# A change to a kernel

A Trainium2 kernel in Tile for eight cores. Each change is traced through the code before it is run; then its result is given, and at the end why.

## The inputs

From the reference program:

~~~python
D_MODEL = 1024
BATCH = 1
SEQ = 512
DEPTH = 1
MLA_HEADS = 8
MLA_Q_LORA = 256
MLA_KV_LORA = 256
MLA_NOPE = 64
MLA_ROPE = 32
MLA_V = 64
ROPE_THETA = 10000.0
DIL_PAIRS = ((128, 1), (512, 4), (2048, 16))
DIL_GROUPS = 3
DIL_HEADS_PER_GROUP = 4
DIL_HEAD_DIM = 128
DIL_HEADS = DIL_GROUPS * DIL_HEADS_PER_GROUP
MEM_LEN = 256
MEM_HEADS = 4
MEM_HEAD_DIM = 128
D_FF = 2816
N_BRANCHES = 3
Q_BLOCK = 128
EPS = 1e-5
ALPHA = (2 * DEPTH) ** 0.25
BETA = (8 * DEPTH) ** -0.25
MLA_OUT = MLA_HEADS * MLA_V
DIL_OUT = DIL_HEADS_PER_GROUP * DIL_HEAD_DIM
DIL_QKV = 3 * DIL_HEADS * DIL_HEAD_DIM
MEM_OUT = MEM_HEADS * MEM_HEAD_DIM
GATE_COLS = N_BRANCHES * D_MODEL
IN_SPLITS = (MLA_Q_LORA, MLA_KV_LORA, MLA_ROPE, DIL_QKV, MEM_OUT, GATE_COLS)
IN_COLS = MLA_Q_LORA + MLA_KV_LORA + MLA_ROPE + DIL_QKV + MEM_OUT + GATE_COLS
kernel_name = "hybrid_gated_mla_dilated_mem_encoder"
_first_inputs = setup_float32
_narrow_inputs = setup_float32
~~~

The reference program's inputs, by name, type and shape, before any split over the cores:

~~~text
x: bfloat16 [1, 512, 1024]
mem: bfloat16 [1, 256, 1024]
w_in: bfloat16 [1, 1024, 8736]
mla_q_norm: bfloat16 [1, 256]
mla_kv_norm: bfloat16 [1, 256]
w_uq: bfloat16 [1, 256, 768]
w_ukv: bfloat16 [1, 256, 1024]
w_mem_kv: bfloat16 [1, 1024, 1024]
w_br_mla: bfloat16 [1, 512, 1024]
w_br_dil: bfloat16 [1, 512, 1024]
w_br_mem: bfloat16 [1, 512, 1024]
w_o: bfloat16 [1, 1024, 1024]
ffn1_w_gate: bfloat16 [1, 1024, 2816]
ffn1_w_up: bfloat16 [1, 1024, 2816]
ffn1_w_down: bfloat16 [1, 2816, 1024]
ffn2_w_gate: bfloat16 [1, 1024, 2816]
ffn2_w_up: bfloat16 [1, 1024, 2816]
ffn2_w_down: bfloat16 [1, 2816, 1024]
ln1_g: bfloat16 [1, 1024]
ln1_b: bfloat16 [1, 1024]
ln2_g: bfloat16 [1, 1024]
ln2_b: bfloat16 [1, 1024]
ln3_g: bfloat16 [1, 1024]
ln3_b: bfloat16 [1, 1024]
~~~

## The kernel

This version passes the check below.

~~~python
import contextlib
import numpy as np
import ml_dtypes
import concourse.bass as bass
from concourse.replica_groups import get_hbm_peer
from concourse import mybir
BF = mybir.dt.bfloat16
F32, FR = mybir.dt.float32, mybir.dt.float32r
I32 = mybir.dt.int32
AF = mybir.ActivationFunctionType
OP = mybir.AluOpType
AX = mybir.AxisListType
GROUPS = [list(range(8))]
ALPHA = 2.0 ** 0.25
EPS = 1e-5
CORE = ("core_a", "core_b", "hbm")
def input_shard_spec():
    return {
        "ffn1_w_gate": (None, None, CORE),
        "ffn1_w_up": (None, None, CORE),
        "ffn1_w_down": (None, CORE, None),
        "ffn2_w_gate": (None, None, CORE),
        "ffn2_w_up": (None, None, CORE),
        "ffn2_w_down": (None, CORE, None),
        "w_uq": (None, None, CORE),
        "w_ukv": (None, None, CORE),
    }
def _rope():
    pos = np.arange(512, dtype=np.float32)
    inv = (1.0 / (10000.0 ** (np.arange(0, 32, 2, dtype=np.float32) / 32))).astype(np.float32)
    ang = pos[:, None] * inv[None, :]
    cos, sin = np.cos(ang).T, np.sin(ang).T
    return np.concatenate([cos, cos, -sin, sin], 0).astype(np.float32)
def _tables():
    cs = _rope()
    order = np.array([8 * j + r for r in range(8) for j in range(64)])
    scale = np.float32(96.0 ** -0.5)
    tq = (cs[:, order] * scale).astype(np.float32)
    kown = np.stack([cs[:, [8 * j + r for j in range(64)]] for r in range(8)]).astype(np.float32)
    lmat = np.zeros((128, 64), np.float32)
    for k in range(64):
        for m in range(64):
            if k % 32 == m % 32:
                lmat[64 + k, m] = 1.0
    tok = np.array([8 * j + b + 4 * u for b in range(2) for u in range(2) for j in range(32)])
    dist = np.zeros((2, 128, 1152), np.float32)
    for s in range(2):
        key = np.array([256 * x + 8 * j + r for x in (-1, 0, 1) for r in range(8) for j in range(32)])
        d0 = np.abs(tok[:, None] + 2 * s - key[None]).astype(np.float32)
        key = np.array([[256 * x + 8 * j + b + 4 * u for x in (-1, 0, 1) for u in range(2) for j in range(32)] for b in range(2) for _ in range(64)])
        d1 = np.abs(tok[:, None] - key).astype(np.float32)
        dist[s, :, 0:768] = np.where(d0 <= 64, d0, 1e30)
        dist[s, :, 768:960] = np.where((d1 <= 256) & (d1 % 4 == 0), d1, 1e30)
        dist[s, :, 960:1152] = np.where((d1 <= 1024) & (d1 % 16 == 0), d1, 1e30)
    sl = (2.0 ** (-8.0 * np.arange(1, 13, dtype=np.float32) / 12)).reshape(3, 4)
    slopes = np.zeros((8, 128, 4), np.float32)
    for c in range(8):
        slopes[c, :, 0:3] = -sl[:, c // 2][None]
        slopes[c, 64 * (c % 2):64 * (c % 2) + 64, 3] = 0.5
    return tq, kown, lmat, dist.astype(ml_dtypes.bfloat16), slopes
def kernel(tc, ins, outs):
    nc = tc.nc
    V, S, G, PE, SP = nc.vector, nc.scalar, nc.gpsimd, nc.tensor, nc.sync
    out = outs[0]
    tq, kown, lmat, dist, slopes = _tables()
    tq_d = nc.inline_tensor(tq, name="tq_tab")
    kown_d = nc.inline_tensor(kown, name="kown_tab")
    lmat_d = nc.inline_tensor(lmat, name="lmat_tab")
    dist_d = nc.inline_tensor(dist, name="dist_tab")
    slopes_d = nc.inline_tensor(slopes, name="slopes_tab")
    consts_d = nc.inline_tensor(np.eye(128, dtype=np.float32).astype(ml_dtypes.bfloat16), name="consts_tab")
    SYNC = mybir.DependencyInfo(mybir.DependencyClass.Sync, mybir.DependencyReason.DATA)
    with contextlib.ExitStack() as es:
        W = es.enter_context(tc.sbuf_pool(name="wts", bufs=1))
        A = es.enter_context(tc.sbuf_pool(name="acts", bufs=1))
        T = es.enter_context(tc.sbuf_pool(name="tmp", bufs=2))
        P = es.enter_context(tc.psum_pool(name="ps", bufs=1))
        es.enter_context(tc.manual_schedule())
        def mmp(shape=(128, 512), dt=F32, name="mm"):
            return P.tile(list(shape), dt, name=name, tag="mm", bufs=4)
        def accp(shape=(128, 512), dt=F32, name="acc"):
            return P.tile(list(shape), dt, name=name, tag="acc", bufs=2)
        def tpp(shape=(128, 1024), dt=BF, name="tp"):
            return P.tile(list(shape), dt, name=name, tag="tp", bufs=1)
        def stp(shape=(128, 512), dt=F32, name="st"):
            return P.tile(list(shape), dt, name=name, tag="st", bufs=1)
        def mm(o, lhsT, rhs, start, stop, **k):
            return PE.matmul(o, lhsT=lhsT, rhs=rhs, start=start, stop=stop, **k)
        def evac(eng, o, i, scale=None):
            if eng == "V":
                if scale is None:
                    return V.tensor_copy(o, i)
                return V.tensor_scalar(out=o, in0=i, scalar1=scale, scalar2=None, op0=OP.mult)
            if scale is None:
                return S.copy(o, i)
            return S.activation(o, i, AF.Copy, scale=scale)
        wsrc = W.tile([128, 512], BF, name="wsrc")
        V.memset(wsrc[:], 1.0)
        epst = W.tile([128, 1], F32, name="epst")
        V.memset(epst[:], EPS)
        def preload(func):
            d = T.tile([128, 1], F32, name="preload")
            S.activation(d[:], epst[:], func)
        def warm(n, cols=512):
            ps = mmp(name="warm")
            for i in range(n):
                mm(ps[:, :cols], wsrc[:, 0:128], wsrc[:, :cols], True, True)
        hold = []
        def load(o, i, **k):
            d = SP.dma_start(out=o, in_=i, **k)
            while hold:
                tc.add_manual_dep(d.ins, hold.pop().ins.name, SYNC)
            return d
        kp = "(k p) f -> p k f"
        x_nat = W.tile([128, 4, 1024], BF, name="x_nat", tag="xw")
        xv = ins["x"][0].rearrange("(t p) d -> p t d", p=128)
        wg1 = W.tile([128, 8, 352], BF, name="wg1", tag="wg")
        wu1 = W.tile([128, 8, 352], BF, name="wu1", tag="wu")
        cst = W.tile([128, 3, 128], BF, name="cst")
        ident, ones_d, ones_c = (cst[:, i, :] for i in range(3))
        load(cst[:, 0, :], consts_d[:])
        G.memset(ones_d, 1 / 1024.0)
        G.memset(ones_c, 1 / 256.0)
        load(x_nat[:, 0, :], xv[:, 0, :])
        load(x_nat[:, 1, :], xv[:, 1, :])
        for k in range(2):
            load(wg1[:, 4 * k:4 * k + 4, :], ins["ffn1_w_gate"][0].rearrange(kp, k=8)[:, 4 * k:4 * k + 4, :])
        for k in range(2):
            load(wu1[:, 4 * k:4 * k + 4, :], ins["ffn1_w_up"][0].rearrange(kp, k=8)[:, 4 * k:4 * k + 4, :])
        load(x_nat[:, 2:4, :], xv[:, 2:4, :])
        pid = SP.partition_id()
        head = pid // 2
        half = pid % 2
        pid_v = V.partition_id()
        half_v = pid_v % 2
        srcs_g = (G.partition_id() // 2) % 2
        def load_down(i):
            wd = W.tile([128, 3, 1024], BF, name=f"wd{i}", tag="wd")
            src = ins[f"ffn{i}_w_down"][0]
            load(wd[:, 0:2, :], src[0:256, :].rearrange("(m p) d -> p m d", p=128))
            load(wd[0:96, 2, :], src[256:352, :])
            return wd
        wd1 = load_down(1)
        eyer = W.tile([128, 128], FR, name="eyer")
        lnt = W.tile([128, 6, 8], BF, name="lnt")
        ln_nat = W.tile([48, 128], BF, name="ln_nat")
        win = ins["w_in"][0].rearrange("(k p) c -> p k c", k=8)
        wdA, wdB, wdC = ([W.tile([128, 2, 4, 128], BF, name=f"wd{s}{i}", tag=f"wd{s}{i}") for i in range(n)] for s, n in (("A", 6), ("B", 2), ("C", 4)))
        hw = ins["w_in"][0].rearrange("(s k p) c -> p s k c", s=2, k=4)
        dilh = hw[:, :, :, 544:5152].rearrange("p s k (g h c) -> p s k g h c", g=9, h=4)
        mqh = hw[:, :, :, 5152:5664].rearrange("p s k (h c) -> p s k h c", h=4)
        memh = ins["w_mem_kv"][0].rearrange("(s k p) (t h c) -> p s k t h c", s=2, k=4, t=2, h=4)
        def load_half(t, i, src):
            load(t[i][:, bass.ds(half, 1)].unsqueeze(3), src)
        def load_dil(t, i, *gs):
            for n, g in enumerate(gs):
                load_half(t, i + n, dilh[:, bass.ds(half, 1), :, g, bass.ds(head, 1), :])
        def wk(t, i, dt):
            return t[i][:, dt // 4, dt % 4, :]
        rs_in = [A.tile([128, 8, 8, 32], BF, name=f"rsin{h}") for h in range(2)]
        rs_out = [A.tile([128, 8, 8, 32], BF, name=f"rsout{h}") for h in range(2)]
        h1own = A.tile([128, 2, 8, 32], BF, name="h1own")
        h1all = A.tile([128, 2, 8, 8, 32], BF, name="h1all")
        CH = ((0, 32), (32, 64))
        h2own = [A.tile([128, 8, b - a], BF, name=f"h2own{a}") for a, b in CH]
        h2all = h1all
        h1flat = h1all[:].rearrange("p h r d j -> p (h r d j)")
        split = lambda t: [t[:].rearrange("p s d j -> p (s d j)")[:, 1024 * i:1024 * i + 1024].rearrange("p (s d j) -> p s d j", s=8, d=4) for i in range(2)]
        c_own = A.tile([128, 5, 64], BF, name="c_own")
        c_all = A.tile([128, 8, 5, 64], BF, name="c_all")
        g_in = [A.tile([128, 8, 3, 32], BF, name=f"g_in{c}") for c in range(2)]
        g_all = [A.tile([128, 8, 3, 32], BF, name=f"g_all{c}") for c in range(2)]
        x_in = [A.tile([128, 8, 3, 32], BF, name=f"x_in{c}") for c in range(2)]
        x_all = [A.tile([128, 8, 3, 32], BF, name=f"x_all{c}") for c in range(2)]
        for c in range(2):
            G.memset(x_in[c][:], 0.0)
        f_in = [A.tile([128, 256], BF, name=f"f_in{a}") for a, b in CH]
        f_all = [h1flat[:, 2048 * c:2048 * c + 2048].rearrange("p (r f) -> p r f", r=8) for c in range(2)]
        km_own = A.tile([128, 2, 128], BF, name="km_own")
        km_rem = A.tile([128, 2, 128], BF, name="km_rem")
        shared = [km_rem[:], *[t[:] for t in wdA + wdB + wdC]] + [t[:] for t in rs_out] + [h1all[:], c_all[:]] + [t[:] for t in g_all + x_all]
        cc = es.enter_context(tc.collective(replica_groups=GROUPS, shared_outs=shared, sems=30))
        sems = list(cc.sems)
        def xchg(o, i, acquire=None, **kw):
            sem = sems.pop(0)
            inc = cc.remote_dma_broadcast_einops(o, i, remote_sem=sem, **kw)
            cc.wait_inc(sem, inc, acquire=[o if acquire is None else acquire])
        def pair(pieces, acquire, sources):
            sem, sent = sems.pop(0), sems.pop(0)
            for arm in tc.SwitchCoreId([mybir.EngineType.Pool], n=128):
                peer = get_hbm_peer(arm.pa)
                inc = loc = 0
                for o, i in pieces(arm.logical % 2):
                    cc.remote_dma(o, i, remote_sem=sem, local_sem=sent, pid=peer.peer_pid, routing_id=peer.peer_routing_id, dma_engine_mask=peer.peer_dma_mask)
                    inc += bin(peer.peer_dma_mask).count("1")
            cc.wait_inc(sent, inc, acquire_for_writing=sources)
            cc.wait_inc(sem, inc, acquire=acquire)
        def share(ts):
            pair(lambda h: [(t[:, h], t[:, h]) for t in ts], [t[:] for t in ts], [t[:] for t in ts])
        load_dil(wdA, 0, 3, 6, 0, 1, 2)
        load_half(wdA, 5, mqh[:, bass.ds(half, 1), :, bass.ds(head, 1), :])
        for i in range(3):
            for k, nm in enumerate("gb"):
                load(ln_nat[16 * i + 8 * k:16 * i + 8 * k + 8, :], ins[f"ln{i + 1}_{nm}"][0].rearrange("(k p) -> k p", k=8))
        xT = W.tile([128, 8, 2, 8, 32], BF, name="xT", tag="xtw")
        def transpose_x(t, hs=(0, 1)):
            for h in hs:
                tp = P.tile([128, 4, 16, 8], BF, name="tpx", tag=("acc", "tp", "st", "acc")[2 * (t % 2) + h], bufs=(2, 1, 1, 2)[2 * (t % 2) + h])
                for d in range(4):
                    PE.transpose(tp[:, d], x_nat[:, t, 128 * (4 * h + d):128 * (4 * h + d) + 128], ident)
                evac("VS"[(h + t) % 2], xT[:, 4 * h:4 * h + 4, t // 2, :, 16 * (t % 2):16 * (t % 2) + 16].rearrange("p d r j -> p d j r"), tp[:])
        class Ffn:
            def __init__(f, n, rhs, wg, wu, wd, rin, rout):
                f.n, f.rhs, f.w, f.wd, f.rin, f.rout = n, rhs, (wg, wu), wd, rin, rout
                f.hT = T.tile([128, 3, 8 * n], BF, name="hT")
                f.vv = []
            def gates(f, parts=((0, 4, (0, 1, 2)), (4, 8, (0, 1, 2)))):
                f.ps = [mmp((128, 2, 8 * f.n)) for _ in range(3)]
                for d0, d1, ms in parts:
                    for m in ms:
                        k = 128 if m < 2 else 96
                        for dt in range(d0, d1):
                            mm(f.ps[m][:k, 0, :], f.w[0][:, dt, 128 * m:128 * m + k], f.rhs(dt), dt == 0, dt == 7)
                for m in range(3):
                    k = 128 if m < 2 else 96
                    th = T.tile([128, 8 * f.n], F32, name="th")
                    S.activation(th[:k], f.ps[m][:k, 0, :], AF.Tanh, scale=0.5)
                    vv = T.tile([128, 8 * f.n], F32, name="vv", bufs=3)
                    V.scalar_tensor_tensor(out=vv[:k], in0=th[:k], scalar=1.0, in1=f.ps[m][:k, 0, :], op0=OP.add, op1=OP.mult)
                    f.vv.append(vv)
            def up(f, m, act=True):
                k = 128 if m < 2 else 96
                ps = f.ps[m]
                for dt in range(8):
                    mm(ps[:k, 1, :], f.w[1][:, dt, 128 * m:128 * m + k], f.rhs(dt), dt == 0, dt == 7)
                if act:
                    f.act(m)
            def up_all(f):
                for d0 in (0, 4):
                    for m in range(3):
                        k = 128 if m < 2 else 96
                        for dt in range(d0, d0 + 4):
                            mm(f.ps[m][:k, 1, :], f.w[1][:, dt, 128 * m:128 * m + k], f.rhs(dt), dt == 0, dt == 7)
                for m in range(3):
                    f.act(m)
            def act(f, m):
                k = 128 if m < 2 else 96
                V.tensor_tensor(out=f.hT[:k, m, :], in0=f.vv[m][:k], in1=f.ps[m][:k, 1, :], op=OP.mult)
            def down(f, engs, mids={}):
                def part(ps, c, o, ms):
                    for m in ms:
                        k = 128 if m < 2 else 96
                        mm(ps[:, o, :, :], f.wd[:k, m, 128 * c:128 * c + 128], f.hT[:k, m, :], m == 0, m == 2)
                first = [mmp((128, 2, 8, f.n)) for _ in range(2)]
                for i in range(2):
                    part(first[i], 2 * i, 0, (0, 1))
                if -1 in mids:
                    mids[-1]()
                per = 8 // len(f.rin)
                for i, (e, d, n) in enumerate(zip(engs, (0, 2, 4, 6, 7), (2, 2, 2, 1, 1))):
                    ps = first[i] if i < 2 else mmp((128, n, 8, f.n))
                    for o in range(n):
                        part(ps, d + o, o, (2,) if i < 2 and o == 0 else (0, 1, 2))
                    h, d0 = d // per, d % per
                    last = evac(e, f.rin[h][:, :, d0:d0 + n, :], ps[:].rearrange("p d r j -> p r d j"), scale=0.25)
                    if d0 + n == per:
                        xchg(f.rout[h], f.rin[h], rearrange="R p S d j -> S p R d j")
                    if i in mids:
                        mids[i]()
                return last
        def rs_start(res, nd=8, pool=None):
            acc = (pool or accp)((128, nd, 32))
            mm(acc[:], eyer[:], res, True, False)
            return acc
        def rs_sum(acc, rout, start=False):
            for r in range(8):
                mm(acc[:], ident, rout[:, r], start and r == 0, r == 7)
        def rs_tree(rout, res):
            t4 = T.tile([128, 4, 8, 32], F32, name="t4", tag="sb", bufs=1)
            y = T.tile([128, 8, 32], F32, name="yt", bufs=1)
            def half(eng, d):
                for o, a, b in ((t4[:, :, d], rout[:, 0:4, d], rout[:, 4:8, d]), (t4[:, 0:2, d], t4[:, 0:2, d], t4[:, 2:4, d]), (t4[:, 0, d], t4[:, 0, d], t4[:, 1, d])):
                    eng.tensor_tensor(out=o, in0=a, in1=b, op=OP.add)
            def last():
                V.tensor_tensor(out=y[:], in0=res, in1=t4[:, 0], op=OP.add)
            return y, half, last
        class Ln:
            def __init__(f, idx, pieces=1):
                f.idx, f.n, f.np = idx, 32, 0
                f.t1 = T.tile([128, 8, 32], F32, name="ln_t1")
                f.ysq = T.tile([128, 8, 32], BF, name="ysq")
                f.ybf = T.tile([128, 8, 32], BF, name="ybf")
                f.nd = 8 // pieces
            def add(f, y, psum=True, eng=V):
                sl = slice(f.nd * f.np, f.nd * f.np + f.nd)
                f.np += 1
                f.y = y
                if psum:
                    V.tensor_copy(f.t1[:, sl], y)
                    f.y, y = f.t1[:], f.t1[:, sl]
                S.activation(f.ysq[:, sl], y, AF.Square)
                eng.tensor_copy(f.ybf[:, sl], y)
            def stats(f):
                f.st = stp((128, 2, f.n))
                for k, src in enumerate((f.ybf, f.ysq)):
                    for dt in range(8):
                        mm(f.st[:, k, :], ones_d, src[:, dt, :], dt == 0, dt == 7)
            def finish(f, outv):
                f.part1()
                f.part2()
                f.scale()
                return f.shift(outv)
            def part1(f, pool=False):
                n = f.n
                var = T.tile([128, n], F32, name="var")
                musq = T.tile([128, n], F32, name="musq")
                f.rstd = T.tile([128, n], F32, name="rstd")
                if not pool:
                    S.activation(musq[:], f.st[:, 0, :], AF.Square)
                    V.tensor_tensor(out=f.t1[:], in0=f.y, in1=f.bc(f.st[:, 0, :]), op=OP.subtract)
                    V.scalar_tensor_tensor(out=var[:], in0=f.st[:, 1, :], scalar=EPS, in1=musq[:], op0=OP.add, op1=OP.subtract)
                    S.activation(f.rstd[:], var[:], AF.Sqrt)
                    V.tensor_tensor(out=f.t1[:], in0=f.t1[:], in1=f.gb(0), op=OP.mult)
                    return
                mean = T.tile([128, n], F32, name="meansb")
                V.tensor_copy(mean[:], f.st[:, 0, :])
                V.tensor_tensor(out=musq[:], in0=mean[:], in1=mean[:], op=OP.mult)
                halves = ((V, slice(0, 4)), (G, slice(4, 8)))
                for eng, sl in halves:
                    eng.tensor_tensor(out=f.t1[:, sl], in0=f.y[:, sl], in1=f.bc(mean[:])[:, sl], op=OP.subtract)
                V.scalar_tensor_tensor(out=var[:], in0=f.st[:, 1, :], scalar=EPS, in1=musq[:], op0=OP.add, op1=OP.subtract)
                S.activation(f.rstd[:], var[:], AF.Sqrt)
                for eng, sl in halves:
                    eng.tensor_tensor(out=f.t1[:, sl], in0=f.t1[:, sl], in1=f.gb(0)[:, sl], op=OP.mult)
            def part2(f):
                V.reciprocal(f.rstd[:], f.rstd[:])
            def bc(f, a):
                return a.unsqueeze(1).to_broadcast([128, 8, f.n])
            def gb(f, k):
                return lnt[:, 2 * f.idx + k, :].unsqueeze(2).to_broadcast([128, 8, f.n])
            def scale(f, sl=slice(0, 8), eng=V):
                eng.tensor_tensor(out=f.t1[:, sl], in0=f.t1[:, sl], in1=f.bc(f.rstd[:])[:, sl], op=OP.mult)
            def shift(f, outv, sl=slice(0, 8), eng=V):
                return eng.tensor_tensor(out=outv, in0=f.t1[:, sl], in1=f.gb(1)[:, sl], op=OP.add)
            def copy32(f, out32):
                G.tensor_tensor(out=f.t1[:], in0=f.t1[:], in1=f.gb(1), op=OP.add)
                G.tensor_scalar(out=out32, in0=f.t1[:], scalar1=ALPHA, scalar2=None, op0=OP.mult)
        class LnTok:
            def __init__(f):
                f.ysq = T.tile([128, 8, 32], BF, name="ysq")
                f.ybf = T.tile([128, 8, 32], BF, name="ybf")
                f.tp = tpp((128, 2, 128))
                f.st = stp((128, 2, 32))
                f.stt = T.tile([128, 2, 32], F32, name="stt")
            def add(f, d0, ys):
                nd = ys[0].shape[1]
                n = len(ys)
                for i in range(n):
                    sl = slice(d0 + nd * i, d0 + nd * i + nd)
                    V.tensor_copy(f.ybf[:, sl], ys[i][:])
                    S.activation(f.ysq[:, sl], ys[i][:], AF.Square)
            def stats(f):
                for k, src in enumerate((f.ybf, f.ysq)):
                    for dt in range(8):
                        mm(f.st[:, k, :], ones_d, src[:, dt, :], dt == 0, dt == 7)
                for dt in range(8):
                    q, e = dt // 2, dt % 2
                    PE.transpose(f.tp[32 * q:32 * q + 32, e, :], f.ybf[:, dt, :], ident)
            def part1(f):
                nv = T.tile([128, 1], F32, name="nvar")
                f.rstd = T.tile([128, 1], F32, name="rstd1")
                f.t1 = T.tile([128, 256], F32, name="ln_t1")
                V.transpose(out=f.stt[:].rearrange("p k t -> p (k t)"), in_=f.st[:].rearrange("p k t -> p (k t)"))
                m = f.stt[:, 0, 0:1]
                V.scalar_tensor_tensor(out=nv[:], in0=m, scalar=m, in1=f.stt[:, 1, 0:1], op0=OP.mult, op1=OP.subtract)
                S.activation(f.rstd[:], nv[:], AF.Sqrt, bias=epst[:], scale=-1.0)
                V.scalar_tensor_tensor(out=f.t1[:], in0=f.tp[:].rearrange("p a b -> p (a b)"), scalar=m, in1=gbt[:, 0, :], op0=OP.subtract, op1=OP.mult)
                V.reciprocal(f.rstd[:], f.rstd[:])
            def store(f, c, q0, nq):
                ps = slice(32 * q0, 32 * (q0 + nq))
                i = V.scalar_tensor_tensor(out=f_in[c][ps], in0=f.t1[ps], scalar=f.rstd[ps, 0:1], in1=gbt[ps, 1, :], op0=OP.mult, op1=OP.add)
                f.send(c, q0, nq)
                return i
            def send(f, c, q0, nq):
                ps = slice(32 * q0, 32 * (q0 + nq))
                xchg(f_all[c][ps], f_in[c][ps], repeat="R t f -> S t R f")
            def out(f, c, q0, nq):
                load(ov[c, q0:q0 + nq], f_all[c][32 * q0:32 * (q0 + nq)])
        ov = out[0].rearrange("(h j r) (q d) -> h q j r d", h=2, r=8, q=4)
        gbt = W.tile([128, 2, 256], BF, name="gbt")
        h1f = A.tile([128, 8, 64], FR, name="h1f")
        h2f = [A.tile([128, 8, b - a], FR, name=f"h2f{a}") for a, b in CH]
        xoT = A.tile([128, 8, 64], FR, name="xoT")
        warm(5)
        for h in range(2):
            transpose_x(0, (h,))
            transpose_x(1, (h,))
        fA = Ffn(32, lambda dt: xT[:, dt, 0], wg1, wu1, wd1, [rs_in[0][:]], [rs_out[0][:]])
        fA.gates(((0, 4, (0, 1)), (4, 8, (0, 1)), (0, 8, (2,))))
        fA.up_all()
        transpose_x(2)
        transpose_x(3)
        rsA = fA.down("VSVVS")
        share(wdA)
        hold.append(rsA)
        load_dil(wdB, 0, 4, 5)
        share(wdB)
        for h in range(2):
            V.tensor_scalar(out=xoT[:, :, 32 * h:32 * h + 32], in0=xT[:, :, h, bass.ds(pid_v, 1), :].rearrange("p d r j -> p d (r j)"), scalar1=ALPHA, scalar2=None, op0=OP.mult)
        fB = Ffn(32, lambda dt: xT[:, dt, 1], wg1, wu1, wd1, [rs_in[1][:]], [rs_out[1][:]])
        fB.gates()
        preload(AF.Sqrt)
        accA = accp((128, 8, 32))
        rs_sum(accA, rs_out[0][:], True)
        yA = T.tile([128, 8, 32], F32, name="yt", bufs=1)
        V.tensor_tensor(out=yA[:], in0=xoT[:, :, 0:32], in1=accA[:], op=OP.add)
        lnA = Ln(0)
        lnA.add(yA[:], psum=False)
        tp = tpp((128, 48))
        PE.transpose(tp[:], ln_nat[:], ident[0:48, 0:48])
        V.tensor_copy(lnt[:].rearrange("p a k -> p (a k)"), tp[:])
        V.tensor_copy(eyer[:], ident)
        fB.up(0)
        lnA.stats()
        lnA.part1()
        fB.up(1)
        lnA.part2()
        lnA.scale()
        fB.up(2)
        h1A = lnA.shift(h1own[:, 0])
        xchg(h1all[:, 0], h1own[:, 0], repeat="R p d j -> S p R d j")
        lnA.copy32(h1f[:, :, 0:32])
        rsB = fB.down("SVSVS")
        accB = rs_start(xoT[:, :, 32:64])
        cng = W.tile([128, 4], BF, name="cng")
        load(cng[:, 0:2], ins["mla_q_norm"][0].rearrange("(k p) -> p k", p=128), allow_slow_non_contiguous=True)
        load(cng[:, 2:4], ins["mla_kv_norm"][0].rearrange("(k p) -> p k", p=128), allow_slow_non_contiguous=True)
        kcs = W.tile([128, 64], F32, name="kcs")
        load(kcs[64:128, :], kown_d[bass.ds(pid, 1), :, :])
        lm = W.tile([128, 64], F32, name="lm")
        load(lm[64:128, :], lmat_d[64:128, :])
        mem_nat = A.tile([128, 1024], BF, name="mem_nat")
        load(mem_nat[:], ins["mem"][0][bass.ds(half * 128, 128), :])
        wc = W.tile([128, 8, 576], BF, name="wc", tag="cw")
        load(wc[:, 0:4, 0:544], win[:, 0:4, 0:544])
        hold.append(h1A)
        load(wc[:, 4:8, 0:544], win[:, 4:8, 0:544])
        hold.append(rsB)
        tqs = W.tile([128, 512], F32, name="tqs")
        wgt = W.tile([128, 8, 384], BF, name="wgt")
        for k in range(2):
            load(wgt[:, 4 * k:4 * k + 4], win[:, 4 * k:4 * k + 4, 5664:8736].rearrange("p k (r c) -> p k r c", r=8)[:, :, bass.ds(pid, 1), :])
        load_dil(wdC, 0, 7, 8)
        for t in range(2):
            load_half(wdC, 2 + t, memh[:, bass.ds(half, 1), :, t, bass.ds(head, 1), :])
        h1sel = A.tile([128, 2, 8, 2, 2, 32], BF, name="h1sel", tag="hs")
        qT = A.tile([128, 4, 2, 2, 64], BF, name="qT")
        kT = A.tile([128, 2, 2, 2, 2, 32], BF, name="kT")
        kv0T = A.tile([128, 2, 2, 256], BF, name="kv0T")
        v0 = A.tile([128, 4, 128], BF, name="v0")
        v12 = A.tile([128, 2, 2, 128], BF, name="v12")
        def select(hf):
            hv = h1all[:, hf].rearrange("p (u s b) d j -> p u s b d j", u=2, s=2)
            for u in range(2):
                V.tensor_copy(h1sel[:, :, :, hf, u, :], hv[:, u, bass.ds(half_v, 1), :, :, :].rearrange("p s b d j -> p (s b) d j"))
        def proj_kv0(hf, eng):
            pk = mmp((128, 2, 256))
            for k in range(2):
                for dt in range(8):
                    mm(pk[:, k, :], wk(wdA, k, dt), h1all[:, hf, :, dt, :], dt == 0, dt == 7)
            evac(eng, kv0T[:, :, hf, :], pk[:])
        def proj_q(hf, pq, q):
            for dt in range(8):
                mm(pq[:, q, :], wk(wdA, 2 + q, dt), h1sel[:, :, dt, hf].rearrange("p b u j -> p b (u j)"), dt == 0, dt == 7)
        def evac_q(hf, pq, eng):
            evac(eng, qT[:, :, hf], pq[:].rearrange("p q (b f) -> p q b f", b=2), scale=128.0 ** -0.5)
        def proj_k(hf, eng):
            pk = mmp((128, 2, 128))
            for g in range(2):
                for dt in range(8):
                    mm(pk[:, g, :], wk(wdB, g, dt), h1sel[:, :, dt, hf].rearrange("p b u j -> p b (u j)"), dt == 0, dt == 7)
            evac(eng, kT[:, :, :, hf].rearrange("p q b u j -> p q b (u j)"), pk[:].rearrange("p q (b f) -> p q b f", b=2))
        def gate_mm(pg, hf, b, d0):
            for dt in range(d0, d0 + 4):
                mm(pg[:], wgt[:, dt, 128 * b:128 * b + 128], h1all[:, hf, :, dt, :], dt == 0, dt == 7)
        def gate_act(pg, hf, b):
            return lambda: S.activation(g_in[hf][:, :, b, :], pg[:], AF.Tanh, scale=0.5)
        def proj_gate(hf, b):
            pg = mmp((128, 8, 32))
            gate_mm(pg, hf, b, 0)
            gate_mm(pg, hf, b, 4)
            return gate_act(pg, hf, b)
        def send_g(hf, b0=0, b1=3):
            sl = slice(b0, b1)
            xchg(g_all[hf][:, :, sl], g_in[hf][:, :, sl], rearrange="R p S b j -> S p R b j")
        select(0)
        proj_kv0(0, "S")
        pq = mmp((128, 4, 128))
        proj_q(0, pq, 0)
        rs_sum(accB, rs_out[1][:])
        lnB = Ln(0)
        lnB.add(accB[:])
        proj_q(0, pq, 1)
        proj_q(0, pq, 2)
        lnB.stats()
        h1B = lnB.finish(h1own[:, 1])
        proj_q(0, pq, 3)
        evac_q(0, pq, "S")
        proj_k(0, "S")
        xchg(h1all[:, 1], h1own[:, 1], repeat="R p d j -> S p R d j")
        G.tensor_copy(wc[:, :, 544:560], wc[:, :, 528:544])
        G.tensor_copy(wc[:, :, 560:576], wc[:, :, 512:528])
        G.memset(tqs[0:64, :], 96.0 ** -0.5)
        share(wdC)
        lnB.copy32(h1f[:, :, 32:64])
        memT = A.tile([128, 8, 128], BF, name="memT")
        for h in range(2):
            tp = P.tile([128, 4, 128], BF, name="tpm", tag="mm", bufs=4)
            for d in range(4):
                PE.transpose(tp[:, d, :], mem_nat[:, 128 * (4 * h + d):128 * (4 * h + d) + 128], ident)
            evac("SV"[h], memT[:, 4 * h:4 * h + 4, :], tp[:])
        pg1 = mmp((128, 8, 32))
        gate_mm(pg1, 0, 1, 0)
        pc = stp((128, 5, 64))
        for t in range(5):
            k = 128 if t < 4 else 64
            o = pc[:, t, :] if t < 4 else pc[64:128, t, :]
            for dt in range(8):
                mm(o, wc[:, dt, 128 * t:128 * t + k], h1own[:, :, dt, :], dt == 0, dt == 7)
        c32 = A.tile([128, 4, 64], F32, name="c32")
        csq = A.tile([128, 4, 64], BF, name="csq")
        S.activation(csq[:], pc[:, 0:4, :], AF.Square)
        kt = A.tile([128, 64], F32, name="kt")
        V.tensor_tensor(out=kt[64:128, :], in0=pc[64:128, 4, :], in1=kcs[64:128, :], op=OP.mult)
        V.tensor_tensor(out=c32[:], in0=pc[:, 0:4, :], in1=cng[:].unsqueeze(2).to_broadcast([128, 4, 64]), op=OP.mult)
        pg0 = mmp((128, 8, 32))
        gate_mm(pg0, 0, 0, 0)
        pst = mmp((128, 3, 64))
        for q in range(2):
            for t in range(2):
                mm(pst[:, q, :], ones_c, csq[:, 2 * q + t, :], t == 0, t == 1)
        mm(pst[64:128, 2, :], lm[64:128, :], kt[64:128, :], True, True)
        gate_mm(pg0, 0, 0, 4)
        ga = [gate_act(pg0, 0, 0)]
        crs = A.tile([128, 128], F32, name="crs")
        S.activation(crs[:].rearrange("p (q j) -> p q j", q=2), pst[:, 0:2, :], AF.Sqrt, bias=epst[:])
        S.copy(c_own[64:128, 4, :], pst[64:128, 2, :])
        xchg(c_all[64:128, :, 4, :], c_own[64:128, 4, :], repeat="R p j -> S p R j")
        V.reciprocal(crs[:], crs[:])
        for q in range(2):
            cd = V.tensor_tensor(out=c_own[:, 2 * q:2 * q + 2, :], in0=c32[:, 2 * q:2 * q + 2, :],
                                 in1=crs[:, 64 * q:64 * q + 64].unsqueeze(1).to_broadcast([128, 2, 64]), op=OP.mult)
        xchg(c_all[:, :, 0:4, :], c_own[:, 0:4, :], repeat="R p t j -> S p R t j")
        hold.append(h1B)
        wuq = W.tile([128, 2, 128], BF, name="wuq")
        load(wuq[:, :, 0:96], ins["w_uq"][0].rearrange("(k p) c -> p k c", p=128))
        wukv = W.tile([128, 2, 128], BF, name="wukv")
        load(wukv[:], ins["w_ukv"][0].rearrange("(k p) c -> p k c", p=128))
        load(tqs[64:128, :], tq_d[:])
        hold.append(cd)
        slp = W.tile([128, 4], F32, name="slp")
        load(slp[:], slopes_d[bass.ds(pid, 1), :, :])
        dists = W.tile([128, 1152], BF, name="dists")
        load(dists[:], dist_d[bass.ds(half, 1), :, :])
        wbd = [W.tile([128, 4, 1024], BF, name="wbdil", tag="xtw"), W.tile([128, 4, 1024], BF, name="wbmem", tag="cw")]
        load(wbd[0][:], ins["w_br_dil"][0].rearrange("(h p) c -> p h c", p=128))
        wbm = W.tile([128, 4, 1024], BF, name="wbm", tag="xw")
        wbmv = ins["w_br_mla"][0].rearrange("(h p) c -> p h c", p=128)
        gate_mm(pg1, 0, 1, 4)
        ga += [gate_act(pg1, 0, 1), proj_gate(0, 2)]
        preload(AF.Tanh)
        for g in ga:
            g()
        send_g(0)
        select(1)
        proj_kv0(1, "S")
        G.tensor_copy(wuq[:, :, 96:112], wuq[:, :, 80:96])
        G.tensor_copy(wuq[:, :, 112:128], wuq[:, :, 64:80])
        ps = mmp((128, 2, 128))
        for dt in range(8):
            mm(ps[:, 0, :], wk(wdC, 2, dt), memT[:, dt, :], dt == 0, dt == 7)
        for dt in range(8):
            mm(ps[:, 1, :], memT[:, dt, :], wk(wdC, 3, dt), dt == 0, dt == 7)
        km = evac("S", km_own[:], ps[:])
        pair(lambda h: [(km_rem[:], km_own[:])], [km_rem[:]], [km_own[:]])
        hold.append(km)
        load(wbd[1][:], ins["w_br_mem"][0].rearrange("(h p) c -> p h c", p=128))
        load(wbm[:, 0:2, :], wbmv[:, 0:2, :])
        wo = [None] * 4 + [W.tile([128, 1024], BF, name=f"wo{k}") for k in range(4, 8)]
        for k in range(4, 8):
            load(wo[k][:], ins["w_o"][0][128 * k:128 * k + 128, :])
        qx = A.tile([128, 512], FR, name="qx")
        kx = A.tile([128, 512], FR, name="kx")
        vx = A.tile([128, 4, 2, 64], BF, name="vx")
        ps = mmp()
        for k in range(2):
            mm(ps[:], wuq[:, k, :], c_all[:, :, k, :], k == 0, k == 1)
        rj = lambda t, c: t[:].rearrange("p (r c j) -> p r c j", r=8, c=2)[:, :, c]
        for c in range(2):
            V.tensor_tensor(out=qx[:, 256 * c:256 * c + 256].rearrange("p (r j) -> p r j", r=8), in0=rj(ps, c), in1=rj(tqs, c), op=OP.mult)
        ps = mmp()
        for k in range(2):
            mm(ps[0:64, :], wukv[:, k, 0:64], c_all[:, :, 2 + k, :], k == 0, k == 1)
        S.copy(kx[0:64, :], ps[0:64, :])
        V.tensor_copy(kx[64:128, :].rearrange("p (r j) -> p r j", r=8), c_all[64:128, :, 4, :])
        ps = mmp((128, 4, 64))
        for t in range(4):
            for e in range(2):
                for k in range(2):
                    mm(ps[64 * e:64 * e + 64, t, :], c_all[:, 2 * t + e, 2 + k, :], wukv[:, k, 64:128], k == 0, k == 1)
        V.tensor_copy(vx[:, :, 0, :], ps[:])
        S.copy(vx[:, :, 1, :], ps[:])
        bias = A.tile([128, 1152], F32, name="bias")
        class Mla:
            def __init__(f, c, t):
                f.c, f.t = c, t
            def s1(f):
                f.ps = mmp()
                mm(f.ps[:], qx[:, 256 * f.c + 128 * f.t:256 * f.c + 128 * f.t + 128], kx[:], True, True)
            def s2(f):
                nm = T.tile([128, 1], F32, name="nm")
                V.tensor_reduce(out=nm[:], in_=f.ps[:], axis=AX.X, op=OP.max, negate=True)
                f.pr = T.tile([128, 512], BF, name="pr", bufs=3)
                f.den = T.tile([128, 1], F32, name="den", bufs=3)
                S.activation(f.pr[:], f.ps[:], AF.Exp, bias=nm[:], accum_out=f.den[:])
            def s4(f, eng="V"):
                rd = T.tile([128, 1], F32, name="rd")
                V.reciprocal(rd[:], f.den[:])
                if eng == "S":
                    S.activation(f.pr[:], f.pr[:], AF.Copy, scale=rd[:])
                else:
                    V.tensor_scalar(out=f.pr[:], in0=f.pr[:], scalar1=rd[:], scalar2=None, op0=OP.mult)
            def s5(f, eng="S"):
                tp = tpx((128, 4, 128))
                for k in range(4):
                    PE.transpose(tp[:, k, :], f.pr[:, 128 * k:128 * k + 128], ident)
                f.pT = T.tile([128, 4, 128], BF, name="pT")
                evac(eng, f.pT[:], tp[:])
            def s7(f, eng="S"):
                po = accp((128, 128))
                for k in range(4):
                    mm(po[:], vx[:, k].rearrange("p e c -> p (e c)"), f.pT[:, k, :], k == 0, k == 3)
                o, i = x_in[f.c][:, 4 * f.t:4 * f.t + 4, 2, :], po[:].rearrange("p (r j) -> p r j", r=4)
                if eng == "S":
                    f.last = S.activation(o, i, AF.Copy, scale=slp[:, 3:4])
                else:
                    f.last = V.tensor_scalar(out=o, in0=i, scalar1=slp[:, 3:4], scalar2=None, op0=OP.mult)
        class Dil:
            def __init__(f, c):
                f.c = c
            def s1(f):
                c = f.c
                f.ps0, f.ps1 = mmp(), mmp()
                q = lambda g: qT[:, g, c].rearrange("p b f -> p (b f)")
                mm(f.ps0[:], q(0), kv0T[:, 0].rearrange("p h f -> p (h f)"), True, True)
                for g in range(2):
                    for b in range(2):
                        mm(f.ps1[64 * b:64 * b + 64, 128 * g:128 * g + 128], qT[:, 1 + g, c, b], kT[:, g, b].rearrange("p h u j -> p (h u j)"), True, True)
            def s1m(f):
                for i, t in enumerate((km_own, km_rem)):
                    mm(f.ps1[:, 256 + 128 * i:384 + 128 * i], qT[:, 3, f.c].rearrange("p b f -> p (b f)"), t[:, 0, :], True, True)
            def s2(f):
                c = f.c
                sb = T.tile([128, 768], F32, name="sb", bufs=1)
                mx = T.tile([128, 4], F32, name="mx")
                nx = T.tile([128, 1], F32, name="nx")
                V.tensor_tensor_reduce(out=sb[:, 0:512], in0=f.ps0[:], in1=bias[:, 256 * (1 - c):256 * (1 - c) + 512], scale=1.0, scalar=-3.0e38, op0=OP.add, op1=OP.max, accum_out=mx[:, 0:1])
                gk = lambda a: a.rearrange("p (g k) -> p g k", g=2)
                V.tensor_tensor_reduce(out=gk(sb[:, 512:768]), in0=gk(f.ps1[:, 0:256]), in1=gk(bias[:, 768:1152])[:, :, 64 * (1 - c):64 * (1 - c) + 128], scale=1.0, scalar=mx[:, 0:1], op0=OP.add, op1=OP.max, accum_out=mx[:, 1:2])
                V.tensor_scalar(out=nx[:], in0=mx[:, 1:2], scalar1=-1.0, scalar2=None, op0=OP.mult)
                f.pr = T.tile([128, 1024], BF, name="prd")
                f.den = T.tile([128, 2], F32, name="dend")
                S.activation(f.pr[:, 0:768], sb[:], AF.Exp, bias=nx[:], accum_out=f.den[:, 0:1])
            def s2m(f):
                nxm = T.tile([128, 1], F32, name="nxm")
                V.tensor_reduce(out=nxm[:], in_=f.ps1[:, 256:512], axis=AX.X, op=OP.max, negate=True)
                S.activation(f.pr[:, 768:1024], f.ps1[:, 256:512], AF.Exp, bias=nxm[:], accum_out=f.den[:, 1:2])
            def s4(f, i=0):
                sl = (slice(0, 768), slice(768, 1024))[i]
                rd = T.tile([128, 1], F32, name="rdd")
                V.reciprocal(rd[:], f.den[:, i:i + 1])
                V.tensor_scalar(out=f.pr[:, sl], in0=f.pr[:, sl], scalar1=rd[:], scalar2=None, op0=OP.mult)
            def s5(f):
                tp = tpx((128, 6, 128))
                for k in range(6):
                    PE.transpose(tp[:, k, :], f.pr[:, 128 * k:128 * k + 128], ident)
                f.pT = T.tile([128, 6, 128], BF, name="pTd")
                evac("V", f.pT[:], tp[:])
            def s5m(f):
                tp = tpx((128, 2, 128))
                for k in range(2):
                    PE.transpose(tp[:, k, :], f.pr[:, 768 + 128 * k:896 + 128 * k], ident)
                f.pTm = T.tile([128, 2, 128], BF, name="pTm")
                evac("S", f.pTm[:], tp[:])
            def s7(f):
                po = accp((128, 2, 2, 2, 32))
                dil = po[:, 0].rearrange("p b u j -> p b (u j)")
                for k in range(4):
                    mm(po[:, 0], v0[:, k, :], f.pT[:, k, :], k == 0, False)
                for b in range(2):
                    for k in range(2):
                        mm(dil[:, b], v12[:, b, k, :], f.pT[:, 4 + k, 64 * b:64 * b + 64], False, b == 1 and k == 1)
                for k in range(2):
                    mm(po[:, 1], (km_own, km_rem)[k][:, 1, :], f.pTm[:, k, :], k == 0, k == 1)
                xv = x_in[f.c][:].rearrange("p (u s b) x j -> p u s b x j", u=2, s=2)
                for x in range(2):
                    f.last = evac("V", xv[:, :, bass.ds(half_v, 1), :, x, :].rearrange("p u s b j -> p (u s) b j"), po[:, x].rearrange("p b u j -> p u b j"), scale=0.5)
        def send_x(c):
            f = lambda t: t[:].rearrange("p s x j -> p s (x j)")
            xchg(f(x_all[c]), f(x_in[c]), rearrange="R p S f -> S p R f", acquire=x_all[c][:])
        def fill_gate(b):
            proj_gate(1, b)()
        pqs = []
        def fill_q(q):
            if q == 0:
                pqs.append(mmp((128, 4, 128)))
            proj_q(1, pqs[0], q)
            if q == 3:
                evac_q(1, pqs[0], "S")
        def fill_k():
            proj_k(1, "V")
            tp = mmp((128, 4, 128), BF)
            for k in range(4):
                PE.transpose(tp[:, k, :], kv0T[:, 1, k // 2, 128 * (k % 2):128 * (k % 2) + 128], ident)
            evac("V", v0[:], tp[:])
        def fill_v12():
            pv = []
            for b in range(2):
                pv.append(accp((128, 2, 128)))
                for dt in range(8):
                    for g in range(2):
                        mm(pv[b][:, g, :], h1sel[:, b, dt].rearrange("p h u j -> p (h u j)"), wk(wdC, g, dt), dt == 0 and g == 0, dt == 7 and g == 1)
            return lambda: [evac("V", v12[:, b], pv[b][:]) for b in range(2)]
        def fill_bias(c, eng):
            for g, (lo, hi) in enumerate((((256, 768), (832, 960), (1024, 1152)), ((0, 256), (768, 832), (960, 1024)))[c]):
                if eng is S:
                    S.activation(bias[:, lo:hi], dists[:, lo:hi], AF.Copy, scale=slp[:, g:g + 1])
                else:
                    eng.tensor_scalar(out=bias[:, lo:hi], in0=dists[:, lo:hi], scalar1=slp[:, g:g + 1], scalar2=None, op0=OP.mult)
        tpi = [0]
        def tpx(shape):
            tpi[0] += 1
            return P.tile(list(shape), BF, name="tpa", tag=("tp", "st")[tpi[0] % 2], bufs=1)
        fill_bias(0, S)
        fill_bias(1, G)
        gy = [A.tile([128, 2, 8, 32], F32, name=f"gy{c}", tag=("hs", f"gy{c}")[c]) for c in range(2)]
        ym = [T.tile([128, 8, 32], F32, name="ym", bufs=1) for c in range(2)]
        mrg = [A.tile([128, 8, 32], BF, name=f"mrg{c}") for c in range(2)]
        asel = [A.tile([128, 4, 2, 32], BF, name=f"asel{c}") for c in range(2)]
        msel = [A.tile([128, 4, 32], BF, name=f"msel{c}") for c in range(2)]
        def pick(c):
            G.tensor_copy(asel[c][:], x_all[c][:].rearrange("p (h s) x j -> p h s x j", s=2)[:, :, bass.ds(srcs_g, 1), 0:2, :].rearrange("p h s x j -> p h (s x) j"))
            mv = x_all[c][:, :, 2, :].rearrange("p (h e) j -> p h e j", e=2)
            G.tensor_tensor(out=msel[c][:], in0=mv[:, :, 0, :], in1=mv[:, :, 1, :], op=OP.add)
        def branch(w, src, pool):
            ps = pool((128, 8, 32))
            for c in range(8):
                for h in range(4):
                    mm(ps[:, c, :], w[:, h, 128 * c:128 * c + 128], src[:, h], h == 0, h == 3)
            return ps
        def branches(c, pools):
            return [branch(w, src, p) for w, src, p in zip((wbd[0], wbd[1], wbm), (asel[c][:, :, 0], asel[c][:, :, 1], msel[c]), pools)]
        def gating(c, ps):
            gv = g_all[c][:].rearrange("p r k j -> p (r k) j").rearrange("p (b d) j -> p b d j", b=3)
            y = gy[c]
            gated = lambda o, b, p: V.scalar_tensor_tensor(out=o, in0=gv[:, b], scalar=1.0, in1=p[:], op0=OP.add, op1=OP.mult)
            gated(y[:, 0], 1, ps[0])
            yield
            gated(y[:, 1], 2, ps[1])
            yield
            eng = (G, V)[c]
            eng.tensor_tensor(out=y[:, 0], in0=y[:, 0], in1=y[:, 1], op=OP.add)
            gated(ym[c][:], 0, ps[2])
            yield
            V.tensor_tensor(out=mrg[c][:], in0=y[:, 0], in1=ym[c][:], op=OP.add)
            yield
        def w_out(c, acc, d0, n):
            for dt in range(n):
                for ct in range(8):
                    mm(acc[:, dt, :], wo[ct][:, 128 * (d0 + dt):128 * (d0 + dt) + 128], mrg[c][:, ct], False, dt == n - 1 and ct == 7)
        MA0, MA1, DA, MB0, DB, MB1 = Mla(0, 0), Mla(0, 1), Dil(0), Mla(1, 0), Dil(1), Mla(1, 1)
        def start(it):
            it.s1()
            it.s2()
        fill_k()
        start(MA0)
        start(MA1)
        DA.s1()
        DA.s1m()
        DA.s2()
        e12 = fill_v12()
        MA0.s4()
        MA1.s4()
        fill_q(0)
        MA0.s5()
        fill_q(1)
        MA1.s5()
        DA.s4()
        e12()
        DA.s2m()
        DA.s5()
        MA0.s7()
        MA1.s7()
        DA.s4(1)
        MB0.s1()
        fill_q(2)
        DA.s5m()
        DA.s7()
        send_x(0)
        pick(0)
        hold.append(DA.last)
        load(wbm[:, 2:4, :], wbmv[:, 2:4, :])
        for k, tag in enumerate(("wdA0", "wdA1", "wdB0", "wdB1")):
            wo[k] = W.tile([128, 1024], BF, name=f"wo{k}", tag=tag)
            load(wo[k][:], ins["w_o"][0][128 * k:128 * k + 128, :])
        fill_q(3)
        MB0.s2()
        fill_gate(1)
        DB.s1()
        DB.s1m()
        MB1.s1()
        MB0.s4("S")
        DB.s2()
        DB.s2m()
        MB1.s2()
        bA = [branch(wbd[0], asel[0][:, :, 0], mmp), branch(wbd[1], asel[0][:, :, 1], accp)]
        MB0.s5()
        DB.s4()
        DB.s4(1)
        fill_gate(2)
        send_g(1, 1, 3)
        MB1.s4()
        DB.s5()
        gA = gating(0, bA)
        next(gA)
        bA.append(branch(wbm, msel[0], mmp))
        DB.s5m()
        next(gA)
        MB0.s7()
        MB1.s5()
        next(gA)
        preload(AF.Sqrt)
        DB.s7()
        next(gA)
        MB1.s7("V")
        acc2 = [rs_start(h1f[:, 4 * h:4 * h + 4, 0:32], 4, mmp) for h in range(2)]
        wg2 = W.tile([128, 8, 352], BF, name="wg2", tag="wg")
        wu2 = W.tile([128, 8, 352], BF, name="wu2", tag="wu")
        wg2v = ins["ffn2_w_gate"][0].rearrange(kp, k=8)
        load(wg2[:, 0:4, :], wg2v[:, 0:4, :])
        hold.append(MB1.last)
        load(wg2[:, 4:8, :], wg2v[:, 4:8, :])
        send_x(1)
        pick(1)
        l2 = [Ln(1, 2), Ln(1)]
        for h in range(2):
            w_out(0, acc2[h], 4 * h, 4)
            l2[0].add(acc2[h][:])
        l2[0].stats()
        acc21 = rs_start(h1f[:, :, 32:64])
        bB = branches(1, (mmp, mmp, accp))
        pg2 = mmp((128, 8, 32))
        gate_mm(pg2, 1, 0, 0)
        gate_mm(pg2, 1, 0, 4)
        l2[0].part1(True)
        l2[0].part2()
        for d0, d1 in ((0, 2), (2, 4), (4, 8)):
            sl = slice(d0, d1)
            l2[0].scale(sl)
            h2A = l2[0].shift(h2own[0][:, sl], sl)
            xchg(h2all[:, 0, :, sl], h2own[0][:, sl], repeat="R p d j -> S p R d j")
        hold.append(h2A)
        load(wu2[:], ins["ffn2_w_up"][0].rearrange(kp, k=8))
        wd2 = load_down(2)
        for k, nm in enumerate(("ln3_g", "ln3_b")):
            for q in range(4):
                load(gbt[32 * q:32 * q + 32, k, :], ins[nm][0][256 * q:256 * q + 256].unsqueeze(0).to_broadcast([32, 256]))
        l2[0].copy32(h2f[0][:])
        preload(AF.Tanh)
        gate_act(pg2, 1, 0)()
        send_g(1, 0, 1)
        gB = gating(1, bB)
        next(gB)
        next(gB)
        F = [Ffn(32, lambda dt, c=c: h2all[:, c, :, dt, :], wg2, wu2, wd2,
                 [rs_in[0][:]] if c == 0 else split(rs_in[1]), [rs_out[0][:]] if c == 0 else split(rs_out[1])) for c in range(2)]
        o30 = A.tile([128, 8, 32], BF, name="o30")
        F[0].gates([(a, b, (0, 1, 2)) for a, b in ((0, 2), (2, 4), (4, 8))])
        for _ in gB:
            pass
        w_out(1, acc21, 0, 8)
        preload(AF.Sqrt)
        l2[1].add(acc21[:])
        F[0].up(0)
        l2[1].stats()
        l2[1].part1()
        preload(AF.Tanh)
        F[0].up(1)
        l2[1].part2()
        l2[1].scale()
        F[0].up(2)
        l2[1].shift(h2own[1][:])
        xchg(h2all[:, 1], h2own[1][:], repeat="R p d j -> S p R d j")
        l2[1].copy32(h2f[1][:])
        F[0].down("VSVVS")
        F[1].gates()
        preload(AF.Sqrt)
        y, half, last = rs_tree(rs_out[0][:], h2f[0][:])
        half(G, slice(4, 8))
        half(V, slice(0, 4))
        F[1].up(0)
        F[1].up(1)
        last()
        n0 = Ln(2)
        n0.add(y[:], psum=False, eng=G)
        F[1].up(2)
        F[1].down("SSSSS", {-1: lambda: (n0.stats(), n0.part1()), 0: n0.part2, 1: lambda: (n0.scale(), n0.shift(o30[:]))})
        accs = [[rs_start(h2f[1][:, 0:4], 4)], [rs_start(h2f[1][:, 4 + 2 * i:6 + 2 * i], 2, (accp, mmp)[i]) for i in range(2)]]
        n1 = LnTok()
        tp = mmp((128, 2, 128), BF)
        for dt in range(8):
            PE.transpose(tp[32 * (dt // 2):32 * (dt // 2) + 32, dt % 2, :], o30[:, dt, :], ident)
        V.tensor_copy(f_in[0][:], tp[:].rearrange("p a b -> p (a b)"))
        n1.send(0, 0, 4)
        for h in range(2):
            nd = 4 // len(accs[h])
            for i, a in enumerate(accs[h]):
                rs_sum(a, F[1].rout[h][:, :, nd * i:nd * i + nd])
            n1.add(4 * h, accs[h])
        n1.stats()
        n1.part1()
        n1.out(0, 0, 2)
        for h in range(2):
            i = n1.store(1, 2 * h, 2)
        hold.append(i)
        n1.out(0, 2, 2)
        for h in range(2):
            n1.out(1, 2 * h, 2)
~~~

## The check

Each version is built for the chip and then run in the instruction-level simulator with its race detector on. The run must end, and the outputs must be finite and agree with the reference within bounds. A version can fail by a data race, a semaphore race, a deadlock, NaN or inf, wrong values, a read of memory that it has not written, or a refusal by the build. The simulator fills memory that was never written with NaN and refuses most reads of bytes that still belong to an earlier tile. Tile gives a tile its slot at its first write; tiles of one tag take their slots in the order in which the code first writes them, while other ready work may be reordered; a deadlock over slots is found when the kernel is built. The race detector takes semaphore waits and drains, with what follows from them, as order. Queue order serves between TensorE's matmuls and transposes, except in the row-tile case below; on another engine it does not order a compute instruction's write after an earlier compute instruction's read, whatever the distance. It also counts as data races, when nothing orders them, two engines on one PSUM bank and 32-partition quadrant, reads included; two matmuls from different row tiles of one tiling mode into one bank and quadrant; and two Pool instructions in which different Q7 cores both read or both write the same 16 partitions, the cores being counted from each operand's start partition. A wait on an engine's compute instruction covers its earlier compute instructions. Most reads of SBUF or PSUM bytes last written under another tensor's name are refused, padding included.

## Change 1, to the kernel above

~~~diff
--- before.py
+++ after.py
@@ -768,10 +768,8 @@
             yield
             gated(y[:, 1], 2, ps[1])
             yield
-            eng = (G, V)[c]
-            eng.tensor_tensor(out=y[:, 0], in0=y[:, 0], in1=y[:, 1], op=OP.add)
             gated(ym[c][:], 0, ps[2])
-            yield
+            V.tensor_tensor(out=y[:, 0], in0=y[:, 0], in1=y[:, 1], op=OP.add)
             V.tensor_tensor(out=mrg[c][:], in0=y[:, 0], in1=ym[c][:], op=OP.add)
             yield
         def w_out(c, acc, d0, n):
@@ -841,15 +839,16 @@
         next(gA)
         preload(AF.Sqrt)
         DB.s7()
-        next(gA)
         MB1.s7("V")
         acc2 = [rs_start(h1f[:, 4 * h:4 * h + 4, 0:32], 4, mmp) for h in range(2)]
         wg2 = W.tile([128, 8, 352], BF, name="wg2", tag="wg")
         wu2 = W.tile([128, 8, 352], BF, name="wu2", tag="wu")
         wg2v = ins["ffn2_w_gate"][0].rearrange(kp, k=8)
         load(wg2[:, 0:4, :], wg2v[:, 0:4, :])
+        load(wu2[:], ins["ffn2_w_up"][0].rearrange(kp, k=8))
         hold.append(MB1.last)
         load(wg2[:, 4:8, :], wg2v[:, 4:8, :])
+        wd2 = load_down(2)
         send_x(1)
         pick(1)
         l2 = [Ln(1, 2), Ln(1)]
@@ -858,10 +857,10 @@
             l2[0].add(acc2[h][:])
         l2[0].stats()
         acc21 = rs_start(h1f[:, :, 32:64])
-        bB = branches(1, (mmp, mmp, accp))
         pg2 = mmp((128, 8, 32))
         gate_mm(pg2, 1, 0, 0)
         gate_mm(pg2, 1, 0, 4)
+        bB = branches(1, (lambda sh: tpp(sh, F32), mmp, accp))
         l2[0].part1(True)
         l2[0].part2()
         for d0, d1 in ((0, 2), (2, 4), (4, 8)):
@@ -870,8 +869,6 @@
             h2A = l2[0].shift(h2own[0][:, sl], sl)
             xchg(h2all[:, 0, :, sl], h2own[0][:, sl], repeat="R p d j -> S p R d j")
         hold.append(h2A)
-        load(wu2[:], ins["ffn2_w_up"][0].rearrange(kp, k=8))
-        wd2 = load_down(2)
         for k, nm in enumerate(("ln3_g", "ln3_b")):
             for q in range(4):
                 load(gbt[32 * q:32 * q + 32, k, :], ins[nm][0][256 * q:256 * q + 256].unsqueeze(0).to_broadcast([32, 256]))
@@ -879,19 +876,16 @@
         preload(AF.Tanh)
         gate_act(pg2, 1, 0)()
         send_g(1, 0, 1)
-        gB = gating(1, bB)
-        next(gB)
-        next(gB)
         F = [Ffn(32, lambda dt, c=c: h2all[:, c, :, dt, :], wg2, wu2, wd2,
                  [rs_in[0][:]] if c == 0 else split(rs_in[1]), [rs_out[0][:]] if c == 0 else split(rs_out[1])) for c in range(2)]
         o30 = A.tile([128, 8, 32], BF, name="o30")
         F[0].gates([(a, b, (0, 1, 2)) for a, b in ((0, 2), (2, 4), (4, 8))])
-        for _ in gB:
+        F[0].up(0)
+        for _ in gating(1, bB):
             pass
         w_out(1, acc21, 0, 8)
         preload(AF.Sqrt)
         l2[1].add(acc21[:])
-        F[0].up(0)
         l2[1].stats()
         l2[1].part1()
         preload(AF.Tanh)
~~~

### Trace

1. Hunks in order.
 - `gating`: the G/V add of `y[:, 0]`, `y[:, 1]` becomes a V add after `ym`, and one yield goes.
 - Attention tail: the fourth `next(gA)` goes; `load(wu2)` and `load_down(2)` move up (tags wu, wd, SP queue).
 - `pg2` is first written before `bB`; `bB[0]` moves from tag mm to tag tp as F32 [128,8,32].
 - The old wu2/wd2 loads go, so `h2A` in `hold` passes to the first gbt load.
 - `gB` and its two `next` calls go; `F[0].up(0)` precedes the whole of `gating(1, bB)`.

2. Does `gating(0)` still finish before `w_out(0, ...)`? Three `next(gA)` remain: after `DB.s5()`, after `DB.s5m()`, after `MB1.s5()`. They run y0; y1; then ym, add and mrg. `bA.append(branch(wbm, msel[0], mmp))` comes after the first `next(gA)`, and `gating` indexes `ps[2]` only on the third. `mrg[0]` is therefore written before `w_out(0, acc2[h], 4 * h, 4)`. The sum has the same operands.

3. Is each operand legal? The V add takes two fp32 SBUF tiles, both starting at partition 0. `gated` has one PSUM input, `p`, and SBUF `gv`; the Trainium skill's PSUM page allows VectorE one PSUM tensor input. Rereading y just after writing it on V needs a semaphore by the VectorE page; Tile generates it from the tracked access.

4. Do the weight loads arrive safely? `wu2` follows `load(wg2[:, 0:4, :]...)` with `hold` empty. Its slot belonged to wu1, last read by `fB.up(2)`; wd1 was last read in `fB.down`. Both are far earlier in PE order, and Tile makes the DMA wait for the release. `wg2[:, 4:8]` still takes `MB1.last`. Rows 96–127 of wd2's third block stay unwritten, but `f.wd[:k, m, ...]` uses k = 96 there. The first gbt load waits for `h2A`, a V instruction that needs no gbt, wu2 or wd2, so SP cannot close a cycle. The first read of gbt is in `LnTok.part1`.

5. Does bB[0] fit tag tp? Its size is 8·32·4 = 1024 bytes of a 2 KiB bank. The `tpx` counter gives MA0 st, MA1 tp, DA.s5 st, DA.s5m tp, MB0 st, DB.s5 tp, DB.s5m st, MB1.s5 tp. The last tp tenant is MB1.s5's, evacuated by S before `MB1.s7("V")`. bB[0] then lives until gating(1); the next tp tenant is `LnTok`, long after. Each c group in `branch` starts with h == 0 and closes at h == 3 before the next starts, so clearing the bank's bits loses no open sum.

6. Can the four mm slots deadlock? Order: bA0, fill_gate(2), bA2, acc2[0], acc2[1], pg2, bB[1], then three from `F[0].gates`. acc2[0], acc2[1], pg2 and bB[1] replace MB1's scores, bA0, the fill_gate(2) tile and bA2, all consumed, bA2 on the third `next(gA)`. Now bB[1] stays live across the gates. The three gate tiles take acc2[0], acc2[1] (freed by `l2[0].add`) and pg2 (freed by `gate_act(pg2, 1, 0)()`, traced earlier on S). That makes exactly 4. `F[0].down` then takes bB[1]'s slot after gating, and a gate slot after its `act`. With bB[0] also in mm there would be five live; the move to tp avoids that.

7. Tag acc: acc21 holds one bank until `l2[1].add`, bB[2] the other until gating's third product. No other acc tile comes between. `w_out(1, acc21, 0, 8)` accumulates with False onto bits set by `rs_start`, untouched because bB[2] is in the other bank.

8. Do the queues cross? PE: pg2, bB, gates, up(0), w_out(1). V: l2[0], vv, act(0), gating(1), l2[1].add. act(0) needs vv and up(0), and w_out needs mrg[1], all earlier in trace. The gates need all cores' h2own[0], which needs no gating(1). `send_g(1, 0, 1)` precedes the gates on every core.

9. Can a peer overwrite `h1all[:, 1]` while pg2 reads it, since `h2all = h1all`? The peer's `h2own[1]` needs its mrg[1], which needs `gv[:, 0]` from this core's `send_g(1, 0, 1)`, which needs `gate_act(pg2...)` after both `gate_mm`. The order holds through the data.

10. Semaphores: no `xchg` or `pair` is added, dropped or swapped. On Pool only the c = 0 add disappears; its result had only V readers, and pick(1) and the sends carry their own dependencies. `ym` with bufs=1 is safe, ym[0] being read by mrg[0] before gating(1).

11. No fault is found. The riskiest access is bB[1] held across `F[0].gates`, closed by pg2's release in `gate_act(pg2, 1, 0)()` before the third gate tile. The forecast is a pass.

Verdict before the run: it passes the check (chance of passing: 90 in 100).

### Result

The version passed the check.

## Why change 1 passed

A near version read memory that it had not written, or went out of bounds:

~~~text
concourse.bass_interp.WorkerFailure: Worker process crashed during simulation: 1 (exit code 1), 2 (exit code 1), 3 (exit code 1), 4 (exit code 1), 5 (exit code 1), 6 (exit code 1), 7 (exit code 1)
Worker 1 raised RuntimeError: Attempt to read data for sbuf tensor g_all1_163 (id: 41) accessed memory that's partially uninitialized
(The other workers' errors are in this exception's `raised`, and on stderr.)
~~~

From that version to this one:

~~~diff
--- before.py
+++ after.py
@@ -858,8 +858,8 @@
         l2[0].stats()
         acc21 = rs_start(h1f[:, :, 32:64])
-        bB = branches(1, (mmp, mmp, accp))
         pg2 = mmp((128, 8, 32))
         gate_mm(pg2, 1, 0, 0)
         gate_mm(pg2, 1, 0, 4)
+        bB = branches(1, (lambda sh: tpp(sh, F32), mmp, accp))
         l2[0].part1(True)
         l2[0].part2()
@@ -875,7 +875,4 @@
         l2[0].copy32(h2f[0][:])
         preload(AF.Tanh)
-        gB = gating(1, bB)
-        next(gB)
-        next(gB)
         gate_act(pg2, 1, 0)()
         send_g(1, 0, 1)
@@ -884,10 +881,10 @@
         o30 = A.tile([128, 8, 32], BF, name="o30")
         F[0].gates([(a, b, (0, 1, 2)) for a, b in ((0, 2), (2, 4), (4, 8))])
-        for _ in gB:
+        F[0].up(0)
+        for _ in gating(1, bB):
             pass
         w_out(1, acc21, 0, 8)
         preload(AF.Sqrt)
         l2[1].add(acc21[:])
-        F[0].up(0)
         l2[1].stats()
         l2[1].part1()
~~~

The read most easily broken is `gv[:, b]` in `gating(1, bB)`. `send_g` stores sender R's three gate blocks at `g_all[1][:, R, 0:3]`. The rearrange in `gating` flattens them to block 3R + k and cuts them into three runs of eight, so every `gv[:, b]` mixes the senders' three slots. `gv[:, 1]` is blocks 8 to 15, and its blocks 9, 12 and 15 are slot 0 of senders 3, 4 and 5. `send_g(1, 1, 3)` fills only slots 1 and 2. Slot 0 comes only with `send_g(1, 0, 1)`.

The near version ran both `next(gB)` above that send. The message names `g_all1_163`, "partially uninitialized", which fits slots 1 and 2 filled and slot 0 empty; the two `next(gB)` are the only reads of `g_all[1]` above that send. `cc.wait_inc` executes nothing by default: the count it announces holds this core's later accesses of the acquired buffer, not those traced above it, so a send below the read cannot hold it.

Here `gating(1, bB)` is created and run after `send_g(1, 0, 1)`, so its reads wait for all three slots. The cause follows from the code's layout and that fact; the message confirms the buffer. The earlier passing kernel was protected by the same order: send first, then `gB`.

On a chip. No chip run of this version is shown, and a pass in the simulator leaves that open.

The trace in hindsight. The forecast was right. Steps 5 and 6 settle the slots: bB[0] in tp, bB[1] and three gate tiles filling four mm slots. The recount agrees. The ordering that the near version broke was never tested: step 8 notes that the send "precedes the gates on every core" but does not ask which slots `gv` reads. Step 9 is false in "needs `gv[:, 0]` from this core's `send_g(1, 0, 1)`": `gv[:, 0]` is blocks 0 to 7, whose slot-0 blocks 0, 3 and 6 belong to senders 0, 1 and 2 only. Senders 3 to 5 reach `gv[:, 1]`, senders 6 and 7 `gv[:, 2]`. Its conclusion holds, since mrg[1] needs all three. No step left an open doubt.

To carry over. When a consumer moves relative to a partial send, work out by index which slots its view covers after every rearrange: here each branch's view needs the slot sent last, so the read must be traced below that send.
